# Side-task slots of the SSD chunks in phase A's first super-tile, and where the fully ordered tail of the FFN phase begins

A Trainium2 kernel in Tile, reviewed for correctness before it was run.

## The reference

~~~python
import math
import jax, jax.numpy as jnp
from jax import lax
import numpy as np
D_MODEL = 1024
BATCH = 1
SEQ = 2048
DEPTH = 1
DEC_BATCH = 8
DEC_SEQ = 4
PAST_LEN = 16384
PAGE_SIZE = 128
N_META = 16
D_MIX = D_MODEL
LRU_WIDTH = D_MIX // 2
LRU_HEADS = 8
LRU_HEAD_DIM = LRU_WIDTH // LRU_HEADS
LRU_C = 8.0
CONV_K = 4
SSD_INNER = D_MIX - LRU_WIDTH
SSD_HEAD_DIM = 64
SSD_HEADS = SSD_INNER // SSD_HEAD_DIM
SSD_GROUPS = 2
SSD_STATE = 128
SSD_CONV_DIM = SSD_INNER + 2 * SSD_GROUPS * SSD_STATE
SSD_CHUNK = 128
D_FF = 3 * D_MODEL
FFN_CONV_K = 3
P_IN = 2 * LRU_WIDTH + SSD_INNER + SSD_CONV_DIM + SSD_HEADS
EPS = 1e-6
kernel_name = "hymba_rglru_ssd_convffn_step"
def rmsnorm(x, g):
    xf = x.astype(jnp.float32)
    y = xf * lax.rsqrt(jnp.mean(xf * xf, axis=-1, keepdims=True) + EPS)
    return (y * g.astype(jnp.float32)).astype(x.dtype)
def causal_dwconv(x, buf, w, b):
    K = w.shape[0]
    L = x.shape[1]
    xp = jnp.concatenate([buf.astype(x.dtype), x], axis=1)
    y = b + sum(xp[:, k:k + L] * w[k] for k in range(K))
    return y, xp[:, L:]
def rg_lru(x, h0, wa, ba, wx, bx, a_param):
    Bsz, L, W = x.shape
    xh = x.reshape(Bsz, L, LRU_HEADS, LRU_HEAD_DIM)
    r = jax.nn.sigmoid(jnp.einsum('blhi,hij->blhj', xh, wa).reshape(Bsz, L, W) + ba)
    i = jax.nn.sigmoid(jnp.einsum('blhi,hij->blhj', xh, wx).reshape(Bsz, L, W) + bx)
    log_a = -LRU_C * r.astype(jnp.float32) * jax.nn.softplus(-a_param.astype(jnp.float32))
    a = jnp.exp(log_a)
    mult = jnp.sqrt(-jnp.expm1(2.0 * log_a))
    b = mult * (i * x).astype(jnp.float32)
    b = b.at[:, 0].add(a[:, 0] * h0.astype(jnp.float32))
    def combine(lft, rgt):
        a_l, b_l = lft
        a_r, b_r = rgt
        return a_l * a_r, a_r * b_l + b_r
    _, h = lax.associative_scan(combine, (a, b), axis=1)
    return h.astype(x.dtype), h[:, -1]
def ssd_chunked(x, dt, A, Bm, Cm, h0):
    Bsz, L, H, P = x.shape
    Q = min(SSD_CHUNK, L)
    pad = (-L) % Q
    xf = x.astype(jnp.float32)
    Bf = Bm.astype(jnp.float32)
    Cf = Cm.astype(jnp.float32)
    if pad:
        pw = ((0, 0), (0, pad))
        xf = jnp.pad(xf, pw + ((0, 0), (0, 0)))
        dt = jnp.pad(dt, pw + ((0, 0),))
        Bf = jnp.pad(Bf, pw + ((0, 0), (0, 0)))
        Cf = jnp.pad(Cf, pw + ((0, 0), (0, 0)))
    nC = (L + pad) // Q
    rep = H // SSD_GROUPS
    xc = xf.reshape(Bsz, nC, Q, H, P)
    dtc = dt.reshape(Bsz, nC, Q, H)
    Bh = jnp.repeat(Bf.reshape(Bsz, nC, Q, SSD_GROUPS, -1), rep, axis=3)
    Ch = jnp.repeat(Cf.reshape(Bsz, nC, Q, SSD_GROUPS, -1), rep, axis=3)
    cs = jnp.cumsum(dtc * A.astype(jnp.float32), axis=2)
    mask = jnp.tril(jnp.ones((Q, Q), dtype=bool))[None, None, :, :, None]
    seg = cs[:, :, :, None, :] - cs[:, :, None, :, :]
    Lmat = jnp.exp(jnp.where(mask, seg, -jnp.inf))
    xdt = xc * dtc[..., None]
    scores = jnp.einsum('bcthn,bcshn->bctsh', Ch, Bh) * Lmat
    y_intra = jnp.einsum('bctsh,bcshp->bcthp', scores, xdt)
    decay_to_end = jnp.exp(cs[:, :, -1:, :] - cs)
    chunk_states = jnp.einsum('bcsh,bcshn,bcshp->bchpn', decay_to_end, Bh, xdt)
    chunk_decay = jnp.exp(cs[:, :, -1, :])
    def step(h, inp):
        dec, st = inp
        return h * dec[..., None, None] + st, h
    hT, h_in = lax.scan(step, h0.astype(jnp.float32),
                        (jnp.swapaxes(chunk_decay, 0, 1), jnp.swapaxes(chunk_states, 0, 1)))
    h_in = jnp.swapaxes(h_in, 0, 1)
    y_inter = jnp.einsum('bcthn,bchpn->bcthp', Ch, h_in) * jnp.exp(cs)[..., None]
    y = (y_intra + y_inter).reshape(Bsz, nC * Q, H, P)[:, :L]
    return y.astype(x.dtype), hT
def mixer(h, n_lead, st_lru_conv, st_lru_h, st_ssd_conv, st_ssd, p, l):
    Bsz, L, _ = h.shape
    proj = h @ p['w_in'][l]
    o1 = LRU_WIDTH
    o2 = o1 + LRU_WIDTH
    o3 = o2 + SSD_INNER
    o4 = o3 + SSD_CONV_DIM
    lru_x, lru_gate, z, xbc, dt_raw = (proj[..., :o1], proj[..., o1:o2], proj[..., o2:o3],
                                       proj[..., o3:o4], proj[..., o4:])
    xc, new_lru_conv = causal_dwconv(lru_x, st_lru_conv, p['lru_conv_w'][l], p['lru_conv_b'][l])
    hl, new_lru_h = rg_lru(xc, st_lru_h, p['lru_wa'][l], p['lru_ba'][l], p['lru_wx'][l],
                           p['lru_bx'][l], p['lru_a_param'][l])
    lru_out = rmsnorm(hl * jax.nn.gelu(lru_gate), p['lru_out_norm'][l])
    xbc_c, new_ssd_conv = causal_dwconv(xbc, st_ssd_conv, p['ssd_conv_w'][l], p['ssd_conv_b'][l])
    xbc_c = jax.nn.silu(xbc_c)
    xs = xbc_c[..., :SSD_INNER].reshape(Bsz, L, SSD_HEADS, SSD_HEAD_DIM)
    Bm = xbc_c[..., SSD_INNER:SSD_INNER + SSD_GROUPS * SSD_STATE].reshape(Bsz, L, SSD_GROUPS, SSD_STATE)
    Cm = xbc_c[..., SSD_INNER + SSD_GROUPS * SSD_STATE:].reshape(Bsz, L, SSD_GROUPS, SSD_STATE)
    dt = jax.nn.softplus((dt_raw + p['ssd_dt_bias'][l]).astype(jnp.float32))
    A = -jnp.exp(p['ssd_a_log'][l].astype(jnp.float32))
    if n_lead > 0:
        y1, h1 = ssd_chunked(xs[:, :n_lead], dt[:, :n_lead], A, Bm[:, :n_lead], Cm[:, :n_lead], st_ssd)
        y2, new_ssd = ssd_chunked(xs[:, n_lead:], dt[:, n_lead:], A, Bm[:, n_lead:], Cm[:, n_lead:], h1)
        ys = jnp.concatenate([y1, y2], axis=1)
    else:
        ys, new_ssd = ssd_chunked(xs, dt, A, Bm, Cm, st_ssd)
    ys = ys + xs * p['ssd_d'][l][:, None]
    ys = ys.reshape(Bsz, L, SSD_INNER)
    ssd_out = rmsnorm(ys * jax.nn.silu(z), p['ssd_out_norm'][l])
    out = jnp.concatenate([lru_out, ssd_out], axis=-1) @ p['w_out'][l]
    return out, new_lru_conv, new_lru_h, new_ssd_conv, new_ssd
def conv_ffn(h, buf, w_up, cw, cb, w_down):
    u = h @ w_up
    u, new_buf = causal_dwconv(u, buf, cw, cb)
    g, v = u[..., :D_FF], u[..., D_FF:]
    return (jax.nn.gelu(g) * v) @ w_down, new_buf
def trunk(x, n_lead, st_lru_conv, st_lru_h, st_ssd_conv, st_ssd, st_ffn_conv, p):
    o_lc, o_lh, o_sc, o_ss, o_fc = [], [], [], [], []
    for l in range(DEPTH):
        h = rmsnorm(x, p['norm_mix'][l])
        m, lc, lh, sc, ss = mixer(h, n_lead, st_lru_conv[l], st_lru_h[l], st_ssd_conv[l], st_ssd[l], p, l)
        x = x + m
        h = rmsnorm(x, p['norm_ffn'][l])
        f, fc = conv_ffn(h, st_ffn_conv[l], p['ffn_w_up'][l], p['ffn_conv_w'][l],
                         p['ffn_conv_b'][l], p['ffn_w_down'][l])
        x = x + f
        o_lc.append(lc); o_lh.append(lh); o_sc.append(sc); o_ss.append(ss); o_fc.append(fc)
    y = rmsnorm(x, p['norm_final'])
    return y, jnp.stack(o_lc), jnp.stack(o_lh), jnp.stack(o_sc), jnp.stack(o_ss), jnp.stack(o_fc)
def setup_inputs(seed: int = 0) -> dict:
    key = jax.random.key(seed)
    ks = iter(jax.random.split(key, 40))
    nrm = lambda shape, s: jax.random.normal(next(ks), shape, jnp.float32) * s
    gain = lambda shape: 1.0 + nrm(shape, 0.02)
    a0 = jax.random.uniform(next(ks), (DEPTH, LRU_WIDTH), jnp.float32, 0.9, 0.999) ** (1.0 / LRU_C)
    lru_a_param = jnp.log(a0) - jnp.log1p(-a0)
    dt0 = jnp.exp(jax.random.uniform(next(ks), (DEPTH, SSD_HEADS), jnp.float32, math.log(1e-3), math.log(1e-1)))
    ssd_dt_bias = dt0 + jnp.log(-jnp.expm1(-dt0))
    ssd_a_log = jnp.log(jax.random.uniform(next(ks), (DEPTH, SSD_HEADS), jnp.float32, 1.0, 16.0))
    return {
        'x_prompt': nrm((BATCH, SEQ, D_MODEL), 1.0),
        'x_sample': nrm((DEC_BATCH, DEC_SEQ, D_MODEL), 1.0),
        'state_lru_conv': nrm((DEPTH, DEC_BATCH, CONV_K - 1, LRU_WIDTH), 1.0),
        'state_lru_h': nrm((DEPTH, DEC_BATCH, LRU_WIDTH), 0.5),
        'state_ssd_conv': nrm((DEPTH, DEC_BATCH, CONV_K - 1, SSD_CONV_DIM), 1.0),
        'state_ssd': nrm((DEPTH, DEC_BATCH, SSD_HEADS, SSD_HEAD_DIM, SSD_STATE), 0.3),
        'state_ffn_conv': nrm((DEPTH, DEC_BATCH, FFN_CONV_K - 1, 2 * D_FF), 1.0),
        'meta_tokens': nrm((N_META, D_MODEL), 1.0),
        'norm_mix': gain((DEPTH, D_MODEL)),
        'w_in': nrm((DEPTH, D_MODEL, P_IN), D_MODEL ** -0.5),
        'lru_conv_w': nrm((DEPTH, CONV_K, LRU_WIDTH), CONV_K ** -0.5),
        'lru_conv_b': nrm((DEPTH, LRU_WIDTH), 0.02),
        'lru_wa': nrm((DEPTH, LRU_HEADS, LRU_HEAD_DIM, LRU_HEAD_DIM), LRU_HEAD_DIM ** -0.5),
        'lru_ba': nrm((DEPTH, LRU_WIDTH), 0.02),
        'lru_wx': nrm((DEPTH, LRU_HEADS, LRU_HEAD_DIM, LRU_HEAD_DIM), LRU_HEAD_DIM ** -0.5),
        'lru_bx': nrm((DEPTH, LRU_WIDTH), 0.02),
        'lru_a_param': lru_a_param,
        'lru_out_norm': gain((DEPTH, LRU_WIDTH)),
        'ssd_conv_w': nrm((DEPTH, CONV_K, SSD_CONV_DIM), CONV_K ** -0.5),
        'ssd_conv_b': nrm((DEPTH, SSD_CONV_DIM), 0.02),
        'ssd_dt_bias': ssd_dt_bias,
        'ssd_a_log': ssd_a_log,
        'ssd_d': gain((DEPTH, SSD_HEADS)),
        'ssd_out_norm': gain((DEPTH, SSD_INNER)),
        'w_out': nrm((DEPTH, D_MIX, D_MODEL), D_MIX ** -0.5),
        'norm_ffn': gain((DEPTH, D_MODEL)),
        'ffn_w_up': nrm((DEPTH, D_MODEL, 2 * D_FF), D_MODEL ** -0.5),
        'ffn_conv_w': nrm((DEPTH, FFN_CONV_K, 2 * D_FF), FFN_CONV_K ** -0.5),
        'ffn_conv_b': nrm((DEPTH, 2 * D_FF), 0.02),
        'ffn_w_down': nrm((DEPTH, D_FF, D_MODEL), D_FF ** -0.5),
        'norm_final': gain((D_MODEL,)),
    }
def reference(x_prompt, x_sample, state_lru_conv, state_lru_h, state_ssd_conv, state_ssd, state_ffn_conv,
              meta_tokens, norm_mix, w_in, lru_conv_w, lru_conv_b, lru_wa, lru_ba, lru_wx, lru_bx,
              lru_a_param, lru_out_norm, ssd_conv_w, ssd_conv_b, ssd_dt_bias, ssd_a_log, ssd_d,
              ssd_out_norm, w_out, norm_ffn, ffn_w_up, ffn_conv_w, ffn_conv_b, ffn_w_down, norm_final):
    p = dict(norm_mix=norm_mix, w_in=w_in, lru_conv_w=lru_conv_w, lru_conv_b=lru_conv_b,
             lru_wa=lru_wa, lru_ba=lru_ba, lru_wx=lru_wx, lru_bx=lru_bx, lru_a_param=lru_a_param,
             lru_out_norm=lru_out_norm, ssd_conv_w=ssd_conv_w, ssd_conv_b=ssd_conv_b,
             ssd_dt_bias=ssd_dt_bias, ssd_a_log=ssd_a_log, ssd_d=ssd_d, ssd_out_norm=ssd_out_norm,
             w_out=w_out, norm_ffn=norm_ffn, ffn_w_up=ffn_w_up, ffn_conv_w=ffn_conv_w,
             ffn_conv_b=ffn_conv_b, ffn_w_down=ffn_w_down, norm_final=norm_final)
    bp = x_prompt.shape[0]
    dtp = x_prompt.dtype
    xp = jnp.concatenate([jnp.broadcast_to(meta_tokens.astype(dtp)[None], (bp, N_META, D_MODEL)), x_prompt], axis=1)
    z_lc = jnp.zeros((DEPTH, bp, CONV_K - 1, LRU_WIDTH), dtp)
    z_lh = jnp.zeros((DEPTH, bp, LRU_WIDTH), jnp.float32)
    z_sc = jnp.zeros((DEPTH, bp, CONV_K - 1, SSD_CONV_DIM), dtp)
    z_ss = jnp.zeros((DEPTH, bp, SSD_HEADS, SSD_HEAD_DIM, SSD_STATE), jnp.float32)
    z_fc = jnp.zeros((DEPTH, bp, FFN_CONV_K - 1, 2 * D_FF), dtp)
    yp, p_lru_conv, p_lru_h, p_ssd_conv, p_ssd, p_ffn_conv = trunk(xp, N_META, z_lc, z_lh, z_sc, z_ss, z_fc, p)
    y_prompt = yp[:, N_META:]
    y_sample, s_lru_conv, s_lru_h, s_ssd_conv, s_ssd, s_ffn_conv = trunk(
        x_sample, 0, state_lru_conv, state_lru_h, state_ssd_conv, state_ssd, state_ffn_conv, p)
    return (y_prompt, y_sample, p_lru_conv, p_lru_h, p_ssd_conv, p_ssd, p_ffn_conv,
            s_lru_conv, s_lru_h, s_ssd_conv, s_ssd, s_ffn_conv)
_first_inputs = setup_inputs
def setup_inputs(seed=0):
    import zlib
    import numpy as np
    out = dict(_first_inputs(seed))
    spreads = {}
    factors = {'lru_ba': 8.0,
     'lru_bx': 8.0,
     'lru_out_norm': 5.319,
     'ssd_d': 4.445,
     'ssd_out_norm': 5.415,
     'norm_ffn': 2.827,
     'ffn_conv_b': 4.73,
     'norm_final': 2.754}
    for name, (base, spread) in spreads.items():
        noise = np.random.default_rng([zlib.crc32(name.encode()), seed]).standard_normal(out[name].shape)
        drawn = base * np.exp(spread * noise) if base else spread * noise
        out[name] = __import__('jax').numpy.asarray(drawn.astype(out[name].dtype))
    for name, factor in factors.items():
        out[name] = (out[name] * factor).astype(out[name].dtype)
    return out
_narrow_inputs = setup_inputs
def setup_inputs(seed=0):
    out = dict(_narrow_inputs(seed))
    wider = {'lru_out_norm': 3.98, 'ssd_out_norm': 3.85, 'norm_ffn': 3.11, 'norm_final': 3.08}
    for name, times in wider.items():
        mean = out[name].mean()
        out[name] = (mean + times * (out[name] - mean)).astype(out[name].dtype)
    return out
_drawn_inputs = setup_inputs
def setup_inputs(seed=0):
    import zlib
    import numpy as np
    out = dict(_drawn_inputs(seed))
    spreads = {}
    factors = {}
    for name, (base, spread) in spreads.items():
        noise = np.random.default_rng([zlib.crc32(name.encode()), seed]).standard_normal(out[name].shape)
        drawn = base * np.exp(spread * noise) if base else spread * noise
        out[name] = __import__('jax').numpy.asarray(drawn.astype(out[name].dtype))
    for name, factor in factors.items():
        out[name] = (out[name] * factor).astype(out[name].dtype)
    return out
~~~

## The kernel before

This version deadlocked:

~~~text
DeadlockException: Deadlock detected!
Tile whi_22391 (needed by I-22393, InstActivation from kernel.py::62) is waiting for a slot of tag 'whi' (without tag= or offset=, a tile's tag is its name) of pool 'w' (bufs=3); all of that tag's slots are held by whi_22317, whi_22321, whi_22387.
Tile sg_22429 (needed by I-22430, InstMatmult from kernel.py::68) is waiting for a slot of tag 'sg' (without tag= or offset=, a tile's tag is its name) of pool 'ps' (bufs=2); all of that tag's slots are held by sg_22395, sg_22412.
If the tiles on a line above must be live at the same time, raise bufs= for their tag or give some of them another tag.
  line 928, in kernel: with tile.TileContext(nc) as tc:
~~~

Parts that the change does not touch are left out, as marked.

~~~python
import contextlib
import math
import concourse.bass as bass
import concourse.tile as tile
from concourse import mybir
F32 = mybir.dt.float32
F32R = mybir.dt.float32r
BF16 = mybir.dt.bfloat16
AF = mybir.ActivationFunctionType
ALU = mybir.AluOpType
MUL, ADD, SUB, MAX = ALU.mult, ALU.add, ALU.subtract, ALU.max
PSUM = bass.MemoryType.PSUM
DRAM = bass.MemoryType.DRAM
P = 128
D = 1024
NS, NSS, NM = 8, 4, 16
SROWS = NS * NSS
MISC = SROWS + NM
NT = 16
EPS = 1e-6
GC1 = 0.044715
GC0 = math.sqrt(2.0 / math.pi)
PLAN_A = [["m", 0, 1], [2, 3, 4], [5, 6, 7], [8, 9, 10], [11, 12, 13], [14, 15]]
PLAN_B = [["m", 0, 1, 2, 3], [4, 5, 6, 7], [8, 9, 10, 11], [12, 13, 14, 15]]
NMAX = 384
SMALL = [("lcw", (4, 4)), ("lcb", (4,)), ("scw", (8, 4)), ("scb", (8,)), ("ba", (4,)), ("bx", (4,)), ("apar", (4,)), ("lon", (4,)), ("son", (4,)), ("dvec", (4,)), ("dtb", (8,)), ("alog", (8,)), ("st_lh", (4, 8)), ("st_lc", (4, 8, 3)), ("st_sc", (8, 8, 3)), ("w_dt", (8, 8)), ("U", (128,)), ("M1", (128,)), ("ones", (128,)), ("wa", (4, 128)), ("wx", (4, 128))]
SMALL_W = sum(math.prod(z) for _, z in SMALL)
NFMAX = 546
AHEAD = 2
START = len(PLAN_A[0])
START2 = 3 * START
GT_BUFS = 2
class Bag:
    pass
def build(tc, i, o):
    nc = tc.nc
    V, A, G, PE = nc.vector, nc.scalar, nc.gpsimd, nc.tensor
    ld = nc.sync.dma_start
    prog = []
    with contextlib.ExitStack() as es:
        es.enter_context(tc.manual_schedule(engines={mybir.EngineType.PE}))
        cp = es.enter_context(tc.tile_pool(name="const", bufs=1))
        wp = es.enter_context(tc.tile_pool(name="w", bufs=3))
        pp = es.enter_context(tc.tile_pool(name="ps", bufs=2, space=PSUM))
        hp = es.enter_context(tc.tile_pool(name="h", bufs=1))
        dp = es.enter_context(tc.tile_pool(name="scr", bufs=1, space=DRAM))
        phase = es.enter_context(contextlib.ExitStack())
        ident = cp.tile([P, P], F32, name="ident", tag="ident")
        gain = cp.tile([P, D], F32, name="gain", tag="gain")
        neghalf = cp.tile([P, 1], F32, name="neghalf", tag="neghalf")
        x2d = [dp.tile([P, D], F32, name=f"x2_{t}", tag=f"x2_{t}") for t in range(NT)]
        x2m = dp.tile([SROWS + 2, D], F32, name="x2_m", tag="x2_m")
        def psum(tag):
            return pp.tile([P, 512], F32, name=tag, tag=tag)
        def load_w(src):
            raw = wp.tile([P, 1024], F32, name="wraw", tag="wraw", bufs=2)
            ld(raw, src)
            return raw
        def split_w(raw):
            hi = wp.tile([P, 1024], F32R, name="whi", tag="whi")
            lo = wp.tile([P, 1024], F32R, name="wlo", tag="wlo")
# ... lines 62 to 64 left out
        def mm3(ps, pairs):
            n = len(pairs)
            for k, ((lh, ll), (rh, rl)) in enumerate(pairs):
                PE.matmul(ps, lh, rh, start=(k == 0), stop=False)
# ... lines 69 to 73 left out
        def tile_mm(ps, w2, yh, yl, ks, off, T):
            prs = []
            for j, k in enumerate(ks):
                wh, wl, _ = w2[j // 2]
                ws = slice((j % 2) * 512, (j % 2) * 512 + 512)
                prs.append(((yh[:, k, off:off + T], yl[:, k, off:off + T]), (wh[:, ws], wl[:, ws])))
            mm3(ps[:T, :], prs)
        def rstd_tile():
            return hp.tile([P, 1], F32, name="rstd", tag="rstd", bufs=8)
        def sum_squares(x, rows, width):
            ss = hp.tile([P, 1], F32, name="nss", tag="nss", bufs=8)
            junk = hp.tile([P, D], BF16, name="junk", tag="junk", bufs=1)
# ... lines 86 to 92 left out
        class Normed:
# ... lines 94 to 97 left out
            def alloc(self):
                if self.h is None:
                    self.h = [hp.tile([P, 8, NFMAX], F32R, name=nm, tag=nm) for nm in ("hhi", "hlo")]
            def norm(self, q, also=None):
                src, off, rows = self.tiles[q]
                x = hp.tile([P, D], F32, name="x", tag="x", bufs=3)
# ... lines 104 to 113 left out
                self.x[q] = x
            def turn(self, q, half):
                self.alloc()
                x = self.x[q]
                _, off, rows = self.tiles[q]
                hhi, hlo = self.h
                c0 = 4 * half
                ps = psum("tr")
                for c in range(4):
# ... lines 123 to 127 left out
                V.tensor_tensor(hlo[:, c0:c0 + 4, off:off + rows], pv, hv.bitcast(F32), op=SUB)
        def add(fn, *srcs):
            prog.append((fn, srcs))
        def weave(main, side):
            for k, (fn, srcs) in enumerate(main):
                add(fn, *srcs)
                for task in side.get(k, ()):
                    add(task)
            assert all(k < len(main) for k in side)
        k = Bag()
        for nm, v in list(locals().items()):
            if nm != "k":
                setattr(k, nm, v)
        k.tail = lambda: None
        h_b = Normed(b_tiles(k, 0, None))
        phase_a(k, h_b)
# ... lines 144 to 149 left out
        for n, (fn, srcs) in enumerate(prog):
# ... lines 151 to 155 left out
            ahead = AHEAD if n >= START2 else 0
            while len(raws) < min(len(flat), used + len(srcs) + AHEAD):
                raws.append(load_w(flat[len(raws)]))
            while len(split) < min(len(flat), used + len(srcs) + ahead):
                split.append(split_w(raws[len(split)]))
            ws = split[used:used + len(srcs)]
            used += len(srcs)
            if fn is k.tail:
                end = es.enter_context(tc.manual_schedule(engines=order))
                continue
            fn(*ws)
def b_tiles(k, si, acc):
    tiles, off = [], 0
    for q, t in enumerate(PLAN_B[si]):
        rows = SROWS + 2 if t == "m" else P
        if acc is None:
            tiles.append((lambda t=t: (k.x2m if t == "m" else k.x2d[t], True), off, rows))
        else:
            tiles.append((lambda q=q: (acc[q][1], False), off, rows))
        off += rows
    return tiles
def softplus_small(k, pool, x, n):
    V, A = k.V, k.A
    def t(nm):
        return pool.tile([P, n], F32, name=nm, tag="sp_" + nm + str(n), bufs=1)
# ... lines 181 to 201 left out
def phase_a(k, h_b):
    V, A, G, PE, ld, i, o, psum, ident = k.V, k.A, k.G, k.PE, k.ld, k.i, k.o, k.psum, k.ident
    add, gain = k.add, k.gain
    c = {}
    E = Bag()
    def x_src(t):
        return i["x_misc"] if t == "m" else i["x_p"][t * P:(t + 1) * P, :]
    def columns(si):
        cols, off = [], 0
        for t in PLAN_A[si]:
            rows = MISC if t == "m" else P
            cols.append((t, off, rows))
            off += rows
        return cols, off
    norms = [k.Normed([(lambda t=t: (x_src(t), True), off, rows) for t, off, rows in columns(si)[0]])
             for si in range(len(PLAN_A))] + [h_b]
    def begin():
        ld(ident, i["ident"])
        ld(gain, i["gmix"])
    def setup():
        ca = k.phase.enter_context(k.tc.tile_pool(name="ca", bufs=1))
        sp = k.phase.enter_context(k.tc.tile_pool(name="sa", bufs=2))
        E.ca, E.sp = ca, sp
        packed = ca.tile([P, SMALL_W], F32, name="packed", tag="packed")
        ld(packed, i["small"])
        pos = 0
        for nm, shp in SMALL:
            w = math.prod(shp)
            v = packed[:, pos:pos + w]
            if len(shp) == 2:
                v = v.rearrange("p (a b) -> p a b", a=shp[0])
            elif len(shp) == 3:
                v = v.rearrange("p (a b c) -> p a b c", a=shp[0], b=shp[1])
            c[nm] = v
            pos += w
        for nm, shp in (("Um", [MISC, MISC]), ("M1m", [MISC, MISC]), ("bmask", [MISC, 9]), ("sel", [40, 8])):
            c[nm] = ca.tile(shp, F32, name=nm, tag=nm)
            ld(c[nm], i[nm])
        for nm, shp, dt in (("wdt", [P, 8, 40], F32R), ("k2", [P, 4], F32), ("nk2", [P, 4], F32), ("hc", [P, 4], F32),
                            ("o_lc", [P, 4, 9, 3], F32), ("o_lh", [P, 4, 9], F32), ("o_sc", [P, 8, 9, 3], F32),
                            ("halo", [P, 12, 3], F32)):
            c[nm] = ca.tile(shp, dt, name=nm, tag=nm)
        wdt, wraw = c["wdt"], c["w_dt"]
        zt = sp.tile([P, 8, 40], F32, name="zt", tag="R")
# ... lines 246 to 256 left out
    G.memset(k.neghalf, -0.5)
    for q in range(len(norms[0].tiles)):
        add(lambda q=q: norms[0].norm(q, begin if q == 0 else None))
    for q in range(len(norms[0].tiles)):
        add(lambda q=q: norms[0].turn(q, 0))
        add(lambda q=q: norms[0].turn(q, 1))
    add(setup)
    for si in range(len(PLAN_A)):
        phase_a_tile(k, E, c, si, columns(si), norms[si], norms[si + 1], x_src)
    def end():
        for nm in ("o_lc", "o_lh", "o_sc"):
            ld(o[nm], c[nm])
        ld(o["o_sp"], E.S)
    add(end)
def phase_a_tile(k, E, c, si, columns, norm, norm2, x_src):
    V, A, G, PE, ld, i, o, psum, ident = k.V, k.A, k.G, k.PE, k.ld, k.i, k.o, k.psum, k.ident
    first, last = si == 0, si == len(PLAN_A) - 1
    cols, N = columns
    nt = len(cols)
    W = (W0 + N - SROWS) if first else N + 3
    NC = W - 3
    main, side = [], {}
    T_ = Bag()
    def at(slot, fn, *args):
        side.setdefault(slot, []).append(lambda: fn(*args))
    def tmp(nm, width=NMAX + 3, bufs=2, rows=P, tag=None):
        return E.sp.tile([rows, width], F32, name=nm, tag=tag or nm, bufs=bufs)
# ... lines 284 to 313 left out
    def dt_turn():
        dt = T_.dt = E.sp.tile([P, 3, 8], F32, name="dt", tag="dt")
# ... lines 316 to 323 left out
        T_.dtA = E.sp.tile([P, 3, 8], F32, name="dtA", tag="dtA")
# ... lines 325 to 327 left out
    def decays():
# ... lines 329 to 339 left out
        if first:
            T = MISC
            dm = E.sp.tile([T, 9, 8], F32, name="dtm", tag="dtm", bufs=1)
# ... lines 343 to 353 left out
    def make_R(q):
        T = cols[q][2]
        R = T_.L[q] = tmp("R", 8 * P)
# ... lines 357 to 359 left out
    def seg(q):
        T = cols[q][2]
        R = T_.L[q]
# ... lines 363 to 368 left out
    def xbc_main(j):
        def fn(w):
# ... lines 371 to 377 left out
            else:
                V.scalar_tensor_tensor(xo[:, :N], th[:, 3:W], 1.0, cv[:, 3:W], op0=ADD, op1=MUL)
            T_.xbc.append(xo)
        return fn
    T_.q = [Bag() for _ in cols]
    def chunk2(q):
# ... lines 384 to 396 left out
        Gm = E.sp.tile([P, 2, P], F32, name="Gm", tag="Gm", bufs=1)
# ... lines 398 to 409 left out
    def misc_blocks(b0, b1):
        t, off, T = cols[0]
        Q, xbc = T_.q[0], T_.xbc
        if b0 == 0:
            Q.psi, Q.psi2 = psum("yy"), psum("yy")
            Q.cm = []
            for g in range(2):
                cm = tmp("cm", NMAX, bufs=1, tag=f"sacc{g}").rearrange("p (b t) -> p b t", b=NS)
                Q.cm.append(cm)
                G.memset(cm, 0.0)
                for b in range(NS):
# ... lines 421 to 460 left out
    def chunk4(q):
        t, off, T = cols[q]
        Q, xbc = T_.q[q], T_.xbc
        if q == 0:
            T_.ys = E.sp.tile([P, 4, NMAX], F32, name="ys", tag="ys", bufs=1)
# ... lines 466 to 482 left out
    def lru_gates(j):
        if j == 0:
            T_.a4 = E.sp.tile([P, 4, NMAX + 3], F32, name="a4", tag="a4", bufs=1)
            T_.m4 = E.sp.tile([P, 4, NMAX + 3], F32, name="m4", tag="m4", bufs=1)
# ... lines 487 to 492 left out
        A.activation(th[:, 3:W], psa[:, :NC], AF.Tanh, scale=0.5, bias=c["ba"][:, j:j + 1])
        A.activation(thi[:, 3:W], psx[:, :NC], AF.Tanh, scale=0.5, bias=c["bx"][:, j:j + 1])
        A.activation(a4[:, j, 3:W], th[:, 3:W], AF.Exp, scale=k2, bias=k2)
        A.activation(th[:, 3:W], th[:, 3:W], AF.Tanh, scale=nk2, bias=nk2)
        V.scalar_tensor_tensor(xi[:, 3:W], thi[:, 3:W], 1.0, xc[:, 3:W], op0=ADD, op1=MUL)
        G.tensor_tensor(thi[:, 3:W], a4[:, j, 3:W], a4[:, j, 3:W], op=MUL)
        V.scalar_tensor_tensor(m4[:, j, 3:W], thi[:, 3:W], 1.0, th[:, 3:W], op0=ADD, op1=MUL)
        T_.h.append(xi)
    def lru_scan():
        a4, m4, hc = T_.a4, T_.m4, c["hc"]
        A.activation(m4[:, :, 3:W], m4[:, :, 3:W], AF.Sqrt)
        for j in range(4):
            h = T_.h[j]
            V.scalar_tensor_tensor(m4[:, j, 3:W], h[:, 3:W], 0.5, m4[:, j, 3:W], op0=MUL, op1=MUL)
            if first:
                G.memset(g7(a4[:, j])[:, :, 2:3], 0.0)
                G.tensor_copy(g7(m4[:, j])[:, :, 2:3], c["st_lh"][:, j, :, None])
                for z in (a4, m4):
                    G.memset(z[:, j, W0 - 1:W0], 0.0)
                V.tensor_tensor_scan(h[:, 2:W], a4[:, j, 2:W], m4[:, j, 2:W], 0.0, op0=MUL, op1=ADD)
                G.tensor_copy(c["o_lh"][:, j, 0:NS, None], g7(h)[:, :, 6:7])
            else:
                V.tensor_tensor_scan(h[:, 3:W], a4[:, j, 3:W], m4[:, j, 3:W], hc[:, j:j + 1], op0=MUL, op1=ADD)
            G.tensor_copy(hc[:, j:j + 1], h[:, W - 1:W])
            if last:
                G.tensor_copy(c["o_lh"][:, j, NS:NS + 1], h[:, W - 1:W])
    def finish(part, j, y, gv):
        if part == 0 and j == 0:
            T_.y = [E.sp.tile([P, 8, NMAX], F32R, name=nm, tag=nm, bufs=1) for nm in ("yhi", "ylo")]
            T_.sacc = [tmp(f"sacc{z}", NMAX, bufs=1) for z in range(2)]
        yhi, ylo = T_.y
        sacc = T_.sacc[part]
        z = 4 * part + j
        A.activation(yhi[:, z, :N], y, AF.Identity, scale=gv[:, j:j + 1])
        V.scalar_tensor_tensor(ylo[:, z, :N], y, gv[:, j:j + 1], yhi[:, z, :N].bitcast(F32), op0=MUL, op1=SUB)
        if j == 0:
            A.activation(sacc[:, :N], y, AF.Square)
        else:
            sq = tmp("gq", NMAX)
            A.activation(sq[:, :N], y, AF.Square)
            G.tensor_tensor(sacc[:, :N], sacc[:, :N], sq[:, :N], op=ADD)
    def gate_main(j):
        def fn(w):
            ps = project(w)
            gt, sq = tmp("gt", NMAX, bufs=GT_BUFS), tmp("gq", NMAX)
            T_.gt = getattr(T_, "gt", {})
            T_.gt[j] = gt
            A.activation(gt[:, :N], ps[:, :N], AF.Copy)
            A.activation(sq[:, :N], ps[:, :N], AF.Square)
            V.scalar_tensor_tensor(sq[:, :N], sq[:, :N], 1.0 / GC1, gt[:, :N], op0=ADD, op1=MUL)
            A.activation(sq[:, :N], sq[:, :N], AF.Tanh, scale=GC0 * GC1)
            V.scalar_tensor_tensor(gt[:, :N], sq[:, :N], 1.0, gt[:, :N], op0=ADD, op1=MUL)
        return fn
    def lru_out(j):
        gt, h = T_.gt[j], T_.h[j]
        if first:
            V.scalar_tensor_tensor(s4(gt[:, 0:SROWS]), s4(gt[:, 0:SROWS]), 0.5, g7(h)[:, :, 3:7], op0=MUL, op1=MUL)
            V.scalar_tensor_tensor(gt[:, SROWS:N], gt[:, SROWS:N], 0.5, h[:, W0:W], op0=MUL, op1=MUL)
        else:
            V.scalar_tensor_tensor(gt[:, :N], gt[:, :N], 0.5, h[:, 3:W], op0=MUL, op1=MUL)
        finish(0, j, gt[:, :N], c["lon"])
    def z_main(j):
        def fn(w):
            ps = project(w)
            gt, sq = tmp("gt", NMAX, bufs=GT_BUFS), tmp("gq", NMAX)
            T_.gt[j] = gt
            A.activation(gt[:, :N], ps[:, :N], AF.Copy)
            A.activation(sq[:, :N], ps[:, :N], AF.Tanh, scale=0.5)
            V.scalar_tensor_tensor(gt[:, :N], sq[:, :N], 1.0, gt[:, :N], op0=ADD, op1=MUL)
        return fn
    def ssd_out(j):
        y = T_.ys[:, j, :N]
        V.scalar_tensor_tensor(y, T_.gt[j][:, :N], 0.5, y, op0=MUL, op1=MUL)
        finish(1, j, y, c["son"])
    T_.rs = {}
    def out_rstd(part):
        ps = psum("yy")
        for q, (t, off, T) in enumerate(cols):
            PE.matmul(ps[:T, q:q + 1], T_.sacc[part][:, off:off + T], c["ones"][:, 0:1], start=True, stop=True)
        for q, (t, off, T) in enumerate(cols):
            r = T_.rs[part, q] = k.hp.tile([P, 1], F32, name="ors", tag="ors", bufs=8)
            V.tensor_scalar(r[:T], ps[:T, q:q + 1], 1.0 / 512, EPS, op0=MUL, op1=ADD)
            G.tensor_tensor(r[:T], r[:T], k.neghalf[:T], op=ALU.pow)
    T_.xo = {}
    def out_main(half, part, q):
        hcol = slice(half * 512, half * 512 + 512)
        def fn(*w):
            t, off, T = cols[q]
            if w:
                T_.w2 = w
            if part == 0:
                x = T_.xo[q] = tmp("xo", 512, bufs=3)
                ld(x[:T], x_src(t)[:, hcol])
            ps = psum("mm")
            k.tile_mm(ps, T_.w2, T_.y[0], T_.y[1], range(4 * part, 4 * part + 4), off, T)
            x = T_.xo[q]
            V.scalar_tensor_tensor(x[:T], ps[:T, :], T_.rs[part, q][:T], x[:T], op0=MUL, op1=ADD)
            if part == 1:
                if t == "m":
                    ld(k.x2m[0:SROWS, hcol], x[0:SROWS, :])
                    ld(k.x2m[SROWS:SROWS + 2, hcol], x[MISC - 2:MISC, :])
                else:
                    ld(k.x2d[t][:, hcol], x)
        return fn
    main.append((dt_main, ()))
    for j in range(8):
        main.append((xbc_main(j), (i["w_in"][12 + j],)))
    for j in range(4):
        main.append((lru_main(j), (i["w_in"][j],)))
    for j in range(4):
        main.append((gate_main(j), (i["w_in"][4 + j],)))
    for j in range(4):
        main.append((z_main(j), (i["w_in"][8 + j],)))
    for half in range(2):
        for part in range(2):
            for q in range(nt):
                main.append((out_main(half, part, q), () if q else tuple(i["w_out"][half, part, z] for z in range(2))))
    f = int(first)
    at(1, dt_turn)
    at(2, make_R, 0)
    at(5 + f, decays)
    at(3, make_R, 1)
    at(6 + f, seg, 0)
    at(8, seg, 1)
    for j in range(4):
        at(10 + j, lru_gates, j)
    at(14, lru_scan)
    for j in range(4):
        at(14 + j, lru_out, j)
    for q in range(nt):
        s0 = 10 + 3 * q + (f if q else 0)
        at(s0, chunk2, q)
        if q == 0 and first:
            for z in range(3):
                at(s0 + z + 1, misc_blocks, 3 * z, 3 * z + 3)
            at(s0 + 3, chunk3, q)
            at(s0 + 4, chunk4, q)
        else:
            at(s0 + 1, chunk3, q)
            at(s0 + 2, chunk4, q)
        if q + 2 < nt:
            at(s0 + 2, make_R, q + 2)
            at(s0 + 4, seg, q + 2)
    at(18, out_rstd, 0)
    for j in range(4):
        at(18 + j, ssd_out, j)
    at(20 + nt, out_rstd, 1)
    nn = len(norm2.tiles)
    if last:
        at(14, ld, k.gain, i["gffn"])
    for q in range(min(3, nn)):
        at(15 + q, norm2.norm, q)
    tail = len(main) - 21
    for z in range(2 * nn):
        slot = 21 + min(tail - 1, 1 + (z * (tail - 1)) // (2 * nn))
        at(slot, norm2.turn, z // 2, z % 2)
        if z % 2 and z // 2 + 3 < nn:
            at(slot, norm2.norm, z // 2 + 3)
    k.weave(main, side)
F0 = 6 * NS
UW = F0 + 2 + 512
NB = 4
NBLK = 24 // NB
def phase_b(k, h_b):
    V, A, G, PE, ld, i, o, psum = k.V, k.A, k.G, k.PE, k.ld, k.i, k.o, k.psum
    c = {}
    E = Bag()
    def setup():
        k.phase.close()
        cb = k.phase.enter_context(k.tc.tile_pool(name="cb", bufs=1))
        E.sp = k.phase.enter_context(k.tc.tile_pool(name="sb", bufs=2))
        for nm, shp in (("fcw", [P, 48, 3]), ("fcb", [P, 48]), ("st_fc", [P, 48, NS, 2]), ("gfin", [P, D]), ("sel4", [P, SROWS])):
            c[nm] = cb.tile(shp, F32, name=nm, tag=nm)
            ld(c[nm], i[nm])
        c["o_fc"] = cb.tile([P, 48, 9, 2], F32, name="o_fc", tag="o_fc")
    def tmp(nm, width, bufs):
        return E.sp.tile([P, width], F32, name=nm, tag=nm, bufs=bufs)
    k.add(setup)
    S = []
    for si in range(len(PLAN_B)):
        t = Bag()
        t.si, t.first = si, si == 0
        t.rows = [SROWS + 2 if z == "m" else P for z in PLAN_B[si]]
        t.N = sum(t.rows)
        t.W = F0 + 2 + (t.N - SROWS - 2) if t.first else t.N + 2
        t.NP = t.N - SROWS - 2 if t.first else t.N
        t.acc = []
        t.norm = h_b if t.first else k.Normed(b_tiles(k, si, t.acc))
        t.p, t.ss = {}, {}
        S.append(t)
    def load_acc(t, q):
        z = PLAN_B[t.si][q]
        x = tmp("acc", D, 9)
        ld(x[:t.rows[q]], k.x2m if z == "m" else k.x2d[z])
        t.acc.append((z, x))
    def up(t, g, tag, w):
        u = tmp("u", UW, 4)
        u6 = u[:, 0:F0].rearrange("p (b k) -> p b k", k=6)
        N, W, o_fc = t.N, t.W, c["o_fc"]
        if t.first:
            G.tensor_copy(u6[:, :, 0:2], c["st_fc"][:, g])
        else:
            G.tensor_copy(u[:, 0:2], o_fc[:, g, NS, :])
        for n0, n1 in ([(0, N)] if N <= 512 else [(0, 274), (274, N)]):
            ps = psum(tag)
            k.group_mm(ps, w, t.norm.h, n0, n1)
            if not t.first:
                A.activation(u[:, 2:W], ps[:, :N], AF.Copy)
            elif n0 == 0:
                A.activation(u6[:, :, 2:6], s4(ps[:, 0:SROWS]), AF.Copy)
                A.activation(u[:, F0:F0 + n1 - SROWS], ps[:, SROWS:n1], AF.Copy)
            else:
                A.activation(u[:, F0 + n0 - SROWS:W], ps[:, :n1 - n0], AF.Copy)
        if t.first:
            G.tensor_copy(o_fc[:, g, 0:NS, :], u6[:, :, 4:6])
        G.tensor_copy(o_fc[:, g, NS, :], u[:, W - 2:W])
        cv = tmp("c", UW, 4)
        fcw = c["fcw"]
        A.activation(cv[:, 2:W], u[:, 2:W], AF.Identity, scale=fcw[:, g, 2:3], bias=c["fcb"][:, g:g + 1])
        for z in (1, 0):
            V.scalar_tensor_tensor(cv[:, 2:W], u[:, z:z + W - 2], fcw[:, g, z:z + 1], cv[:, 2:W], op0=MUL, op1=ADD)
        return cv
    def up_g(t, kk):
        def fn(w):
            cg = up(t, kk, "mm", w)
            A.activation(cg[:, 2:t.W], cg[:, 2:t.W], AF.Gelu_apprx_tanh)
            t.cg = cg
        return fn
    def up_v(t, kk):
        def fn(w):
            cv = up(t, 24 + kk, "yy", w)
            cg, W, NP = t.cg, t.W, t.NP
            b, j = kk // NB, kk % NB
            if j == 0:
                t.p[b] = [E.sp.tile([P, NB, 512], F32R, name=nm, tag=nm, bufs=2) for nm in ("phi", "plo")]
                if t.first:
                    t.p[b].append(E.sp.tile([P, NB, SROWS], F32, name="pm", tag="pm", bufs=2))
            phi, plo = t.p[b][:2]
            p = tmp("p", 512, 2)
            if t.first:
                v6 = lambda z: z[:, 0:F0].rearrange("p (b k) -> p b k", k=6)[:, :, 2:6]
                V.tensor_tensor(s4(t.p[b][2][:, j, :]), v6(cg), v6(cv), op=MUL)
                V.tensor_tensor(p[:, :NP], cg[:, F0 + 2:W], cv[:, F0 + 2:W], op=MUL)
            else:
                V.tensor_tensor(p[:, :NP], cg[:, 2:W], cv[:, 2:W], op=MUL)
            V.tensor_copy(phi[:, j, :NP], p[:, :NP])
            V.tensor_tensor(plo[:, j, :NP], p[:, :NP], phi[:, j, :NP].bitcast(F32), op=SUB)
        return fn
    def down(t, b, half, q, off):
        def fn(*w):
            if w:
                t.w2 = w
            z, x = t.acc[q]
            ps = psum("sg")
            if z == "m":
                samples(t, b, half, ps, x)
                return
            rows = P
            k.tile_mm(ps, t.w2, t.p[b][0], t.p[b][1], range(NB), off, rows)
            xv = x[:rows, half * 512:half * 512 + 512]
            V.tensor_tensor(xv, xv, ps[:rows, :], op=ADD)
            if b == NBLK - 1:
                t.ss[q, half] = k.sum_squares(xv, rows, 512)
        return fn
    def store(t, q):
        z, x = t.acc[q]
        rows = SROWS if z == "m" else P
        ss = [t.ss[q, h] for h in range(2)]
        r = k.rstd_tile()
        G.tensor_scalar(r[:rows], ss[0][:rows], 1.0 / D, EPS, op0=MUL, op1=ADD)
        G.tensor_scalar(r[:rows], ss[1][:rows], 1.0 / D, r[:rows], op0=MUL, op1=ADD)
        G.tensor_tensor(r[:rows], r[:rows], k.neghalf[:rows], op=ALU.pow)
        dst = o["y_s"] if z == "m" else o["y_p"][z * P:(z + 1) * P, :]
        for h in range(2):
            hs = slice(h * 512, h * 512 + 512)
            V.scalar_tensor_tensor(x[:rows, hs], x[:rows, hs], r[:rows], c["gfin"][:rows, hs], op0=MUL, op1=MUL)
            ld(dst[:, hs], x[:rows, hs])
    def samples(t, b, half, ps, x):
        hs = slice(half * 512, half * 512 + 512)
        for j in range(NB):
            PE.matmul(ps[SROWS * j:SROWS * (j + 1), :], t.p[b][2][:, j, :],
                      t.w2[j // 2][2][:, (j % 2) * 512:(j % 2) * 512 + 512], start=True, stop=True)
        if b == 0:
            if half == 0:
                t.sacc = tmp("sacc", D, 1)
            V.tensor_copy(t.sacc[:, hs], ps)
        else:
            V.tensor_tensor(t.sacc[:, hs], t.sacc[:, hs], ps, op=ADD)
        if b == NBLK - 1 and half == 1:
            for h in range(2):
                hs = slice(h * 512, h * 512 + 512)
                ps = psum("sg")
                PE.matmul(ps[:SROWS, :], c["sel4"], t.sacc[:, hs], start=True, stop=True)
                V.tensor_tensor(x[:SROWS, hs], x[:SROWS, hs], ps[:SROWS, :], op=ADD)
                t.ss[0, h] = k.sum_squares(x[:SROWS, hs], SROWS, 512)
    def ups(t, b):
        r = []
        for kk in range(b * NB, (b + 1) * NB):
            r.append((up_g(t, kk), (i["w_up"][kk],)))
            r.append((up_v(t, kk), (i["w_up"][24 + kk],)))
        return r
    def downs(t, b):
        r = []
        last = len(PLAN_B[t.si]) - 1
        for half in range(2):
            off = 0
            for q, z in enumerate(PLAN_B[t.si]):
                if b == NBLK - 1 and half == 1 and q > 1:
                    r.append((lambda q=q: store(t, q - 2), ()))
                r.append((down(t, b, half, q, off),
                          () if q else tuple(i["w_down"][half, b * NB // 2 + y] for y in range(NB // 2))))
                off += 0 if z == "m" else P
        if b == NBLK - 1:
            for q in (last - 1, last):
                r.append((lambda q=q: store(t, q), ()))
        return r
    work = [(t, b) for t in S for b in range(NBLK)]
    for q in range(len(S[0].rows)):
        k.add(lambda q=q: load_acc(S[0], q))
    for fn, srcs in ups(*work[0]):
        k.add(fn, *srcs)
    for n, (t, b) in enumerate(work):
        dn = downs(t, b)
        nxt = ups(*work[n + 1]) if n + 1 < len(work) else []
        if n + 1 == len(work):
            k.add(k.tail)
        if b == NBLK - 1 and nxt:
            t2 = work[n + 1][0]
            nq, nq0 = len(t2.rows), len(t.rows)
            for z, (fn, srcs) in enumerate(dn):
                k.add(fn, *srcs)
                lo, hi = (min(2 * nq, y * 2 * nq // (2 * nq0 - 1)) for y in (z, z + 1))
                for y in range(lo, hi):
                    k.add(lambda y=y, t2=t2: t2.norm.turn(y // 2, y % 2))
                    if y % 2 and y // 2 + 3 < nq:
                        k.add(lambda y=y, t2=t2: t2.norm.norm(y // 2 + 3))
            for fn, srcs in nxt:
                k.add(fn, *srcs)
            continue
        if b == NBLK - 2 and t.si + 1 < len(S):
            t2 = S[t.si + 1]
            for q in range(len(t2.rows)):
                k.add(lambda q=q, t2=t2: load_acc(t2, q))
            for q in range(min(3, len(t2.rows))):
                k.add(lambda q=q, t2=t2: t2.norm.norm(q))
        h = len(dn) // 2
        for fn, srcs in nxt[:4] + dn[:h] + nxt[4:] + dn[h:]:
            k.add(fn, *srcs)
    k.add(lambda: ld(o["o_fc"], c["o_fc"]))
OUTS = {
    "y_p": (2048, D), "y_s": (SROWS, D), "o_lc": (P, 4, 9, 3), "o_lh": (P, 4, 9), "o_sc": (P, 8, 9, 3),
    "o_sp": (P, 512), "o_ss": (NS, P, 512), "o_fc": (P, 48, 9, 2),
}
def layout(inp):
    import numpy as np
    inp = {k: np.asarray(v) for k, v in inp.items()}
    f = np.float32
    a = {}
    def chan(v, g):
        return v.reshape((g, P) + v.shape[1:]).swapaxes(0, 1)
    a["x_p"] = inp["x_prompt"][0]
    a["x_misc"] = np.concatenate([inp["x_sample"].reshape(SROWS, D), inp["meta_tokens"]], 0)
    w_in = inp["w_in"][0]
    a["w_in"] = w_in[:, :2560].reshape(8, P, 20, P).transpose(2, 1, 0, 3).reshape(20, P, 1024)
    a["w_dt"] = w_in[:, 2560:].reshape(8, P, 8).transpose(1, 0, 2)
    a["w_up"] = inp["ffn_w_up"][0].reshape(8, P, 48, P).transpose(2, 1, 0, 3).reshape(48, P, 1024)
    a["w_down"] = inp["ffn_w_down"][0].reshape(12, 2, P, 2, 512).transpose(3, 0, 2, 1, 4).reshape(2, 12, P, 1024)
    a["w_out"] = inp["w_out"][0].reshape(2, 2, 2, P, 2, 512).transpose(4, 0, 1, 3, 2, 5).reshape(2, 2, 2, P, 1024)
    a["gmix"] = np.broadcast_to(inp["norm_mix"][0], (P, D))
    a["gffn"] = np.broadcast_to(inp["norm_ffn"][0], (P, D))
    a["gfin"] = np.broadcast_to(inp["norm_final"], (P, D))
    a["lcw"] = chan(inp["lru_conv_w"][0].T, 4)
    a["lcb"] = chan(inp["lru_conv_b"][0], 4)
    a["scw"] = chan(inp["ssd_conv_w"][0].T, 8)
    a["scb"] = chan(inp["ssd_conv_b"][0], 8)
    a["fcw"] = chan(inp["ffn_conv_w"][0].T, 48)
    a["fcb"] = chan(inp["ffn_conv_b"][0], 48)
    a["ba"] = chan(inp["lru_ba"][0], 4)
    a["bx"] = chan(inp["lru_bx"][0], 4)
    a["apar"] = chan(inp["lru_a_param"][0], 4)
    a["lon"] = chan(inp["lru_out_norm"][0], 4)
    a["son"] = chan(inp["ssd_out_norm"][0], 4)
    a["dvec"] = chan(np.repeat(inp["ssd_d"][0], 64), 4)
    a["dtb"] = np.broadcast_to(inp["ssd_dt_bias"][0], (P, 8))
    a["alog"] = np.broadcast_to(inp["ssd_a_log"][0], (P, 8))
    for nm, w in (("wa", inp["lru_wa"][0]), ("wx", inp["lru_wx"][0])):
        b = np.zeros((P, 4, P), w.dtype)
        for h in range(8):
            s = slice((h % 2) * 64, (h % 2) * 64 + 64)
            b[s, h // 2, s] = w[h]
        a[nm] = b
    a["st_lc"] = inp["state_lru_conv"][0].reshape(NS, 3, 4, P).transpose(3, 2, 0, 1)
    a["st_lh"] = inp["state_lru_h"][0].reshape(NS, 4, P).transpose(2, 1, 0)
    a["st_sc"] = inp["state_ssd_conv"][0].reshape(NS, 3, 8, P).transpose(3, 2, 0, 1)
    a["st_ss"] = inp["state_ssd"][0].reshape(NS, 512, P).transpose(0, 2, 1)
    a["st_fc"] = inp["state_ffn_conv"][0].reshape(NS, 2, 48, P).transpose(3, 2, 0, 1)
    idx = np.arange(P)
    a["ident"] = np.eye(P, dtype=f)
    a["U"] = (idx[:, None] <= idx[None, :]).astype(f)
    a["M1"] = (idx[:, None] > idx[None, :]).astype(f)
    a["ones"] = np.ones((P, P), f)
    blk = np.concatenate([np.arange(SROWS) // NSS, np.full(NM, NS)])
    same = (blk[:, None] == blk[None, :]).astype(f)
    a["Um"] = a["U"][:MISC, :MISC] * same
    a["M1m"] = a["M1"][:MISC, :MISC] * same
    a["bmask"] = (blk[:, None] == np.arange(9)[None, :]).astype(f)
    sel = np.zeros((40, 8), f)
    sel[np.arange(8), np.arange(8)] = 1
    sel[32 + np.arange(8), np.arange(8)] = 1
    a["sel"] = sel
    a["sel4"] = np.tile(np.eye(SROWS, dtype=f), (P // SROWS, 1))
    a["small"] = np.concatenate([a.pop(k).reshape(P, -1) for k, _ in SMALL], 1)
    return {k: np.ascontiguousarray(v) for k, v in a.items()}
def unlayout(r):
    import numpy as np
    def seq(z, k):
        z = np.asarray(z).reshape(P, -1, 9, k).transpose(2, 3, 1, 0).reshape(9, k, -1)
        return z[NS][None, None], z[:NS][None]
    p_lc, s_lc = seq(r["o_lc"], 3)
    p_sc, s_sc = seq(r["o_sc"], 3)
    p_fc, s_fc = seq(r["o_fc"], 2)
    lh = np.asarray(r["o_lh"]).transpose(2, 1, 0).reshape(9, 512)
    sps = np.asarray(r["o_sp"]).T.reshape(1, 1, 8, 64, P)
    sss = np.asarray(r["o_ss"]).transpose(0, 2, 1).reshape(1, NS, 8, 64, P)
    out = (np.asarray(r["y_p"])[None], np.asarray(r["y_s"]).reshape(NS, NSS, D),
           p_lc, lh[NS][None, None], p_sc, sps, p_fc, s_lc, lh[:NS][None], s_sc, sss, s_fc)
    return tuple(np.ascontiguousarray(z) for z in out)
def kernel(**inputs):
    import concourse.bacc as _bacc
    from concourse.bass_utils import run_bass_kernel_spmd as _run
    arrays = layout(inputs)
    nc = _bacc.Bacc("TRN2", target_bir_lowering=False, num_devices=1)
    i = {k: nc.dram_tensor("in_" + k, a.shape, mybir.dt.from_np(a.dtype), kind="ExternalInput").ap()
         for k, a in arrays.items()}
    o = {k: nc.dram_tensor("out_" + k, s, F32, kind="ExternalOutput").ap() for k, s in OUTS.items()}
    with tile.TileContext(nc) as tc:
        build(tc, i, o)
    r = _run(nc, [{"in_" + k: a for k, a in arrays.items()}], core_ids=[0]).results[0]
    return unlayout({k: r["out_" + k] for k in OUTS})
~~~

## The change

The kernel emits one list of steps with PE in program order, and near the end it also puts further engines in program order so that the last tiles drain in a chosen sequence. The change starts that ordered tail inside the last block's second half, after its first down projection, when every weight split has already been emitted. It also gives the first super-tile the chunk spacing used by all the others, `s0 = 10 + 3 * q`, so that its last chunk finishes before the gated output steps read it.

~~~diff
--- before.py
+++ after.py
@@ -619,9 +619,9 @@
     at(14, lru_scan)
     for j in range(4):
         at(14 + j, lru_out, j)
     for q in range(nt):
-        s0 = 10 + 3 * q + (f if q else 0)
+        s0 = 10 + 3 * q
         at(s0, chunk2, q)
         if q == 0 and first:
             for z in range(3):
                 at(s0 + z + 1, misc_blocks, 3 * z, 3 * z + 3)
@@ -796,8 +796,10 @@
         last = len(PLAN_B[t.si]) - 1
         for half in range(2):
             off = 0
             for q, z in enumerate(PLAN_B[t.si]):
+                if b == NBLK - 1 and half == 1 and q == 1 and t is S[-1]:
+                    r.append((k.tail, ()))
                 if b == NBLK - 1 and half == 1 and q > 1:
                     r.append((lambda q=q: store(t, q - 2), ()))
                 r.append((down(t, b, half, q, off),
                           () if q else tuple(i["w_down"][half, b * NB // 2 + y] for y in range(NB // 2))))
@@ -813,10 +815,8 @@
         k.add(fn, *srcs)
     for n, (t, b) in enumerate(work):
         dn = downs(t, b)
         nxt = ups(*work[n + 1]) if n + 1 < len(work) else []
-        if n + 1 == len(work):
-            k.add(k.tail)
         if b == NBLK - 1 and nxt:
             t2 = work[n + 1][0]
             nq, nq0 = len(t2.rows), len(t.rows)
             for z, (fn, srcs) in enumerate(dn):
~~~

## The check

The check is the build for the chip, then a run in the instruction-level simulator with its race detector on. The run must end, and the outputs must be finite and agree with the reference within bounds. The ways it can end:

A. it passes
B. a data race: two accesses to the same memory (SBUF, PSUM or DRAM) that nothing orders, a PSUM bank conflict among them
C. a semaphore race: a wait that different increments can meet, or an increment or clear that is not ordered with a wait and can change what the wait sees
D. deadlock or hang: instructions wait on each other for ever, whether the build finds the cycle, the simulator stops, or the run times out
E. NaN or inf turns up in an output or on the way
F. wrong values: finite, but they differ from the reference by more than the check allows
G. a read of memory that was never written or still holds another tile's data, or an access out of bounds
H. the build refuses the kernel: no space, an operand or instruction that the hardware rules do not allow, or a check of the builder such as low-precision accumulation
I. the chip stops the program with an error

## The review, before the run

**The old deadlock.** The old tail began before half 0 of the last block.
- The first `down` there has two sources and `ahead` is 2, so both half-1 splits were emitted inside the ordered region.
- `whi` has 3 slots: two half-0 weights plus one half-1 weight. The fourth tile waits for PE to finish all four half-0 tiles.
- PE's third tile waits for one of the 2 `sg` slots. Their release is `V.tensor_tensor(xv, xv, ps[:rows, :], op=ADD)`, which comes after the blocked split in program order. The report shows this cycle.

**The new tail.** The list is now half 0 q0–q3, half 1 q0, tail, q1, store 0, q2, store 1, q3, store 2, store 3.
- Half-1 weights are split at half 0 q0, while only PE is ordered, so the `sg` adds may pass the waiting split. Earlier blocks rely on the same pattern.
- No source remains after the marker, so nothing in the tail needs `whi`, `wlo` or `wraw`.
- `sg` in the tail: q2 needs q0's add, which precedes the marker, and q3 needs q1's add, which is earlier on the same engine. `store(t, 0)` needs the two q0 sums, both earlier. No edge points backwards.
- `nss` has 8 slots, and the last block makes exactly 8. `rstd` has 8 slots for 4 stores.
- `fn is k.tail` still matches, because the same lambda object is stored. The condition fires once: `S[-1]` has four tiles, and `q == 1` occurs once with `half == 1`. The last iteration has empty `nxt`, so `dn` is added whole and in order.

**Phase A, first super-tile (nt = 3).**
- Before, `chunk4(2)` sat at slot 19, after `ssd_out(0)` at 18, which reads all N columns of `T_.ys`. Now `chunk2/3/4(2)` sit at 16/17/18. Within slot 18 the chunk loop registers `chunk4(2)` ahead of `ssd_out(0)`, so the read follows the writes. Other super-tiles have f = 0 and are unchanged.
- Slot 13 now runs gates(3), `misc_blocks(6, 9)`, `chunk3(0)`, `chunk2(1)`. Slot 14 runs scan, `lru_out(0)`, `chunk4(0)`, `seg(2)`, `chunk3(1)`.
- If block 8 (meta) writes the state in `misc_blocks`, chunk 1 sees it. `seg(1)` at 8 and `seg(2)` at 14 precede their chunks.
- `sacc0`/`sacc1` are shared with `cm`. The visible uses of `cm` are in `misc_blocks`, which ends at 13; `finish` first writes `sacc0` at 14.
- `gt` with 2 slots: each third tile's predecessor is consumed one slot earlier. `out_rstd(0)` at 18 follows `lru_out(3)` at 17. `out_rstd(1)` at 23 precedes part 1 at 24.

**Least trusted place.** `chunk2(1)` now precedes `chunk4(0)` in PE's fixed order.
- `Q.psi, Q.psi2 = psum("yy"), psum("yy")` take both `yy` slots from slot 11. If they are freed only by work behind PE instructions of `chunk4(0)`, and `chunk2(1)` needs a `yy` bank, PE stops for ever.
- A one-slot SBUF tile such as `Gm`, read late by chunk 0 and needed by PE within `chunk2(1)`, would do the same.
- Those bodies are not shown. The likely split frees psi in `chunk3(0)`, which stays ahead of `chunk2(1)`. The four PSUM tags at two buffers fill the eight banks given by the Trainium skill's PSUM page, so there is no spare.

**Rest.** The edit touches no shape, dtype or arithmetic. Tile still derives the semaphores from program order. The earlier build never reached the simulator, so a hidden value fault from earlier edits remains possible.

A 0.66, B 0.03, C 0.01, D 0.16, E 0.02, F 0.05, G 0.04, H 0.02, I 0.01.

Forecast: A

## The result

The version passed the check.

## Why

**The tail and the `whi` slots.** The earlier run decides this place.
- Each split is emitted up to two sources ahead: `while len(split) < min(len(flat), used + len(srcs) + ahead):`.
- The last block's half-0 weights are therefore split at the half-1, q0 step of the block before: whi_22317 and whi_22321. Its half-1 weights are split at its own half-0, q0 step: whi_22387 and whi_22391. After them in code order come sg_22395 (q0), sg_22412 (q1) and sg_22429 (q2).
- The waiter whi_22391 stands after its holders but before every half-0 matmul of the last block. Its slot comes free when PE has run the half-0 matmuls that read one of the two half-0 weights, q3's among them.
- PE, in program order, stops at sg_22429. That slot comes free through `V.tensor_tensor(xv, xv, ps[:rows, :], op=ADD)` on sg_22395, which stands after the split in code order.
- With the marker in front of this step, the add could not overtake the split, and the cycle closed. That the vector engine is among `order`, and has an instruction of the split in front of the add, is inferred; those lines are left out.

**Why the new marker works.** It stands after the half-1, q0 step.
- All four splits, the four half-0 adds and the first half-1 add are now in front of it, where only PE is held in order.
- After the marker no step has sources, so no `whi`, `wlo` or `wraw` tile is asked for.
- The `sg` tiles of q1, q2 and q3 need the adds of half-0 q3, half-1 q0 and half-1 q1. Each stands earlier in code order.
- `store(t, q - 2)` reads two `nss` sums already emitted. The block makes eight of these for eight slots.
- The small slip is the old one: a marker in front of a step that still emits splits.

**The first super-tile's `ys`.**
- `T_.ys` is made in `chunk4` for q 0, and `ssd_out(j)` reads `T_.ys[:, j, :N]`.
- With `f` in `s0`, `chunk4(2)` fell in slot 19, behind `ssd_out(0)` in slot 18.
- With `s0 = 10 + 3 * q` it falls in slot 18. It is registered before `at(18 + j, ssd_out, j)`, so the writes come first and the dependency is tracked in that order.
- If `chunk4` fills only its own columns, the old spacing would have read columns not yet written. The old build stopped earlier, so this is not run.

**Chunks now closer together.**
- Slot 13 runs `misc_blocks(6, 9)`, `chunk3(0)`, `chunk2(1)`. Slot 14 runs `chunk4(0)`, `seg(2)`, `chunk3(1)`. So any PE work of `chunk2(1)` now precedes any PE work of `chunk4(0)`.
- Two `yy` tiles are made at `Q.psi, Q.psi2 = psum("yy"), psum("yy")` in slot 11; they take both banks at their first writes, which are not shown. No matmul of `chunk2(1)` may need a slot whose release hangs on a PE instruction of `chunk4(0)`.
- The build and the run ended, so no such cycle exists.

**What stays open.** Which instruction frees `psi`, `psi2` and `Gm`, and how much slack remains, cannot be read from the shown lines. Nothing isolates the two edits: no run has only one of them.

## On a chip

The pass covers ordering and values in the simulator only; no chip run is shown. The Trainium skill's PSUM page says that two engines on one bank and quadrant at once raise an error and can corrupt data, so the chip relies on the generated waits around all eight banks being as tight as the race detector found them. Nothing shown compares the F32R hi/lo products on the chip with the simulator's.

## The review in hindsight

The forecast was right, and the deciding step was sound: "No source remains after the marker, so nothing in the tail needs `whi`, `wlo` or `wraw`." It follows from the split loop and from every step after the marker having an empty source tuple, and it moves the `whi` waiter named in the earlier report out of the ordered region. The slot count for `chunk4(2)` against `ssd_out(0)` was also worked out from the registration order and holds.

One step was a guess. "The likely split frees psi in `chunk3(0)`" could not be checked, because those bodies are left out. The review said so and gave the deadlock 0.16, which is fair for a new PE order while `psi` and `psi2` may hold both `yy` banks.

One step was stated more firmly than the lines allow. The old cycle was told as if the vector engine were known to be in `order` and known to have a split instruction ahead of the add. The report fits that well, but the list of engines and the rest of `split_w` are not printed.

## What to carry to other kernels

When a region fixes the program order of more engines, list every tile first written inside it and check that no slot it needs is released by an instruction later in the same order. Prefetched work counts where it is emitted, not where it is used, so count the look-ahead before placing the start of such a region. When steps are scheduled by slot numbers, write out the registration order within each shared slot and check that every write that a whole-width reader is meant to see stands before that reader.
